# A change to a kernel

A Trainium2 kernel in Tile. Each change is traced through the code before it is run; then its result is given, and at the end why.

## The inputs

From the reference program:

~~~python
D_MODEL = 1024
BATCH = 1
SEQ = 1024
DEPTH = 2
GRID_W = 64
CTX_LEN = 256
N_EVEN = (DEPTH + 1) // 2
N_ODD = DEPTH // 2
D_FF = 4 * D_MODEL
N_MOD = 6
EPS = 1e-6
F32 = jnp.float32
MLA_HEADS = 8
MLA_NOPE = 64
MLA_ROPE = 32
MLA_V = 64
MLA_QK = MLA_NOPE + MLA_ROPE
MLA_Q_RANK = 3 * D_MODEL // 8
MLA_KV_RANK = D_MODEL // 4
ROPE_THETA = 10000.0
Q_BLOCK = 128
GLA_HEADS = 4
GLA_DK = 64
GLA_DV = 128
GLA_GATE_RANK = 16
GLA_GATE_NORM = 16.0
GLA_CHUNK = 64
GDN_HEADS = 8
GDN_DK = 64
GDN_DV = 128
GDN_CONV = 3
GDN_CHUNK = 64
EVEN_SPLITS = (MLA_Q_RANK, MLA_KV_RANK, MLA_ROPE,
               GLA_HEADS * GLA_DK, GLA_HEADS * GLA_DK, GLA_HEADS * GLA_DV, GLA_HEADS * GLA_DV,
               2 * GLA_GATE_RANK)
EVEN_IN = 2240
MIX_WIDTH = MLA_HEADS * MLA_V + GLA_HEADS * GLA_DV
GDN_QKV = 2 * GDN_HEADS * GDN_DK + GDN_HEADS * GDN_DV
ODD_SPLITS = (GDN_QKV, GDN_HEADS * GDN_DV, 2 * GDN_HEADS, 2 * GDN_HEADS)
ODD_IN = 3104
GDN_WIDTH = GDN_HEADS * GDN_DV
def setup_inputs(seed: int = 0) -> dict:
    key = jax.random.key(seed)
    ks = iter(jax.random.split(key, 40))
    nrm = lambda shape, scale: jax.random.normal(next(ks), shape, F32) * scale
    gain = lambda shape: 1.0 + 0.05 * jax.random.normal(next(ks), shape, F32)
    d = D_MODEL
    dt = jnp.exp(jax.random.uniform(next(ks), (N_ODD, 2, GDN_HEADS), F32, np.log(1e-3), np.log(1e-1)))
    return {
        "x": nrm((BATCH, SEQ, d), 1.0),
        "c": nrm((BATCH, d), 1.0),
        "ctx": nrm((BATCH, CTX_LEN, d), 1.0),
        "c_ctx": nrm((d,), 1.0),
        "ada_w": nrm((DEPTH, d, N_MOD * d), 0.5 * d ** -0.5),
        "ada_b": nrm((DEPTH, N_MOD * d), 0.02),
        "norm1_w": gain((DEPTH, d)),
        "norm2_w": gain((DEPTH, d)),
        "mlp_w1": nrm((DEPTH, d, D_FF), d ** -0.5),
        "mlp_w2": nrm((DEPTH, D_FF, d), D_FF ** -0.5),
        "even_w_in": nrm((N_EVEN, d, EVEN_IN), d ** -0.5),
        "mla_q_norm": gain((N_EVEN, MLA_Q_RANK)),
        "mla_w_uq": nrm((N_EVEN, MLA_Q_RANK, MLA_HEADS * MLA_QK), MLA_Q_RANK ** -0.5),
        "mla_kv_norm": gain((N_EVEN, MLA_KV_RANK)),
        "mla_w_ukv": nrm((N_EVEN, MLA_KV_RANK, MLA_HEADS * (MLA_NOPE + MLA_V)), MLA_KV_RANK ** -0.5),
        "gla_gate_up": nrm((N_EVEN, 2, GLA_GATE_RANK, GLA_HEADS * GLA_DK), GLA_GATE_RANK ** -0.5),
        "gla_gate_bias": nrm((N_EVEN, 2, GLA_HEADS * GLA_DK), 0.1),
        "gla_o_norm": gain((N_EVEN, GLA_DV)),
        "even_w_out": nrm((N_EVEN, MIX_WIDTH, d), MIX_WIDTH ** -0.5),
        "gdn_w_in": nrm((N_ODD, d, ODD_IN), d ** -0.5),
        "gdn_conv_w": nrm((N_ODD, GDN_CONV, GDN_QKV), GDN_CONV ** -0.5),
        "gdn_a_log": jnp.log(jax.random.uniform(next(ks), (N_ODD, 2, GDN_HEADS), F32, 1.0, 16.0)),
        "gdn_dt_bias": dt + jnp.log(-jnp.expm1(-dt)),
        "gdn_o_norm": gain((N_ODD, GDN_DV)),
        "gdn_w_out": nrm((N_ODD, GDN_WIDTH, d), GDN_WIDTH ** -0.5),
        "final_norm": gain((d,)),
    }
def setup_inputs(seed=0):
    import zlib
    import numpy as np
    out = dict(_drawn_inputs(seed))
    spreads = {}
    factors = {'ctx': 2.806,
     'c_ctx': 2.895,
     'mla_q_norm': 8.0,
     'mla_w_uq': 3.226,
     'mla_kv_norm': 8.0,
     'gla_gate_bias': 8.0,
     'gla_o_norm': 7.385,
     'gdn_o_norm': 27.253,
     'norm2_w': 3.581}
    for name, (base, spread) in spreads.items():
        noise = np.random.default_rng([zlib.crc32(name.encode()), seed]).standard_normal(out[name].shape)
        drawn = base * np.exp(spread * noise) if base else spread * noise
        out[name] = jnp.asarray(drawn.astype(out[name].dtype))
    for name, factor in factors.items():
        out[name] = (out[name] * factor).astype(out[name].dtype)
    return out
~~~

## The kernel

This version passes the check below. Parts that the changes do not touch are left out, as marked.

~~~python
from contextlib import ExitStack
import numpy as np
import concourse.bass as bass
import concourse.tile as tile
from concourse import mybir
from concourse._compat import with_exitstack
F32 = mybir.dt.float32
F32R = mybir.dt.float32r
I32 = mybir.dt.int32
AF = mybir.ActivationFunctionType
ALU = mybir.AluOpType
AX = mybir.AxisListType
PSUM = bass.MemoryType.PSUM
DRAM = bass.MemoryType.DRAM
D = 1024
KD = D // 128
LAT = 1024
CTX = 256
T = LAT + CTX
NT = T // 128
# ... lines 21 to 24 left out
BLOCKS = [(0, 512), (512, 512), (1024, 256)]
# ... lines 26 to 28 left out
def hybrid_backbone(ctx: ExitStack, tc: tile.TileContext, a, out, taps=None):
    nc = tc.nc
    taps = taps or {}
    V, S, G, PE = nc.vector, nc.scalar, nc.gpsimd, nc.tensor
    def pool(stack, name, bufs=1, **kw):
        return stack.enter_context(tc.tile_pool(name=name, bufs=bufs, reuse_waits="tile", **kw))
# ... lines 35 to 42 left out
    def after(ins, prev):
        if prev is not None:
            tc.add_manual_dep(ins.ins, prev.ins.name,
                              mybir.DependencyInfo(mybir.DependencyClass.NoSync, mybir.DependencyReason.DATA), reason="order")
        return ins
# ... lines 48 to 73 left out
    def lane(gen, weight=1.0, front=False):
        lanes.insert(0 if front else len(lanes), (gen, weight))
        return gen
    cc = const.tile([128, KD, 2], F32, name="cc")
    nc.sync.dma_start(out=cc, in_=a["cc"])
    ident = const.tile([128, 128], F32, name="ident")
# ... lines 80 to 87 left out
    S.activation(out=sc, in_=cc, func=AF.Silu)
# ... lines 89 to 92 left out
    def ada_lane(l, mods, cols, wpool, accpool, ppool, ptag, wait=1):
        nj = cols // 128
        for m in mods:
            for u in range(m * D // cols, (m + 1) * D // cols):
# ... lines 97 to 106 left out
                for _ in range(wait):
                    yield None
                pt = ppool.tile([128, nj, 2], F32, name="adat", tag=ptag)
                for j in range(nj):
                    for c in range(2):
                        PE.matmul(pt[:, j, c:c + 1], acc[c][:, j * 128:(j + 1) * 128], ones, start=True, stop=True)
                us = slice(u * nj, (u + 1) * nj)
                V.tensor_tensor(out=mod[l][:, us, :], in0=pt, in1=adab[:, l, us].unsqueeze(2).to_broadcast([128, nj, 2]), op=ALU.add)
# ... lines 115 to 117 left out
    def ada_first(m, half, wpool, ypool, ppool):
        u = 2 * m + half
        py = ppool.tile([128, 512], F32, name="py", tag="q")
# ... lines 121 to 125 left out
        V.tensor_copy(out=y[:2], in_=py[:2])
        pt = ppool.tile([128, 4, 2], F32, name="adat", tag="q")
        for j in range(4):
            PE.matmul(pt[:, j, :], y[:2, j * 128:(j + 1) * 128], ident[:2, :2], start=True, stop=True)
        us = slice(u * 4, u * 4 + 4)
        V.tensor_tensor(out=mod[0][:, us, :], in0=pt, in1=adab[:, 0, us].unsqueeze(2).to_broadcast([128, 4, 2]), op=ALU.add)
        if m == 1:
            ada_scales(0, 0, slice(4 * half, 4 * half + 4))
    def ada_scales(l, which, ks=slice(0, KD)):
# ... lines 135 to 138 left out
    def split(src, hi, lo, lo_eng, hi_scale=None):
        if hi_scale is None:
            S.copy(out=hi, in_=src)
# ... lines 142 to 144 left out
    def load_w(src, wp, n=1024, wbufs=None, eng=None, sp=None):
        st = (sp or wp).tile([128, n], F32, name="wst", tag="wst", **({"bufs": wbufs} if wbufs else {}))
        nc.sync.dma_start(out=st, in_=src)
        hi = wp.tile([128, n], F32R, name="whi", tag="whi")
# ... lines 149 to 151 left out
    def mm3(ps, hi_w, lo_w, hi_x, lo_x, first, last):
        PE.matmul(ps, hi_w, hi_x, start=first, stop=False)
        PE.matmul(ps, hi_w, lo_x, start=False, stop=False)
        PE.matmul(ps, lo_w, hi_x, start=False, stop=last)
# ... lines 156 to 165 left out
    def rsqrt_small(p, ssq, n, dim, gain=1.0):
        m, m2, t, y = (p.tile([128, n], F32, name=x, tag=x) for x in ("rs_m", "rs_m2", "rs_t", "rs_y"))
        s0 = p.tile([128, n], I32, name="rs_s", tag="rs_s")
        g2 = gain * gain
        V.tensor_scalar(out=m, in0=ssq, scalar1=-0.5 / (dim * g2), scalar2=-0.5 * EPS / g2, op0=ALU.mult, op1=ALU.add)
        V.tensor_scalar(out=s0, in0=m.bitcast(I32), scalar1=-0.5, scalar2=1597463007.0 - 2.0 ** 22 - 2.0 ** 30, op0=ALU.mult, op1=ALU.add)
        V.tensor_scalar(out=m2, in0=m, scalar1=3.375, scalar2=None, op0=ALU.mult)
        r = s0.bitcast(F32)
        V.tensor_tensor(out=t, in0=r, in1=r, op=ALU.mult)
        V.tensor_tensor(out=t, in0=t, in1=m, op=ALU.mult)
        V.scalar_tensor_tensor(out=t, in0=t, scalar=5.0 / 3.0, in1=t, op0=ALU.add, op1=ALU.mult)
        V.scalar_tensor_tensor(out=y, in0=t, scalar=1.25, in1=r, op0=ALU.add, op1=ALU.mult)
        V.tensor_tensor(out=t, in0=y, in1=y, op=ALU.mult)
        V.tensor_tensor(out=t, in0=t, in1=m2, op=ALU.mult)
        V.scalar_tensor_tensor(out=y, in0=t, scalar=2.25, in1=y, op0=ALU.add, op1=ALU.mult)
        return y
    def rsqrt_pool(p, ssq, n, dim):
        m, t, u, y = (p.tile([128, n], F32, name=x, tag=x) for x in ("rp_m", "rp_t", "rp_u", "rp_y"))
        s0 = p.tile([128, n], I32, name="rp_s", tag="rp_s")
        G.tensor_scalar(out=m, in0=ssq, scalar1=-0.5 / dim, scalar2=-0.5 * EPS, op0=ALU.mult, op1=ALU.add)
        G.tensor_scalar(out=s0, in0=m.bitcast(I32), scalar1=-0.5, scalar2=1597463007.0 - 2.0 ** 22 - 2.0 ** 30, op0=ALU.mult, op1=ALU.add)
        r = s0.bitcast(F32)
        for _ in range(3):
# ... lines 189 to 194 left out
    def stat_lane(hs, c0, n, tp, small, pp, ptag, dim, inc=False, engs=(V, G)):
        acc = []
        for i, h in enumerate(hs):
            sq = tp.tile([128, 512], F32, name="sq", tag="t")
            S.activation(out=sq[:, :n], in_=h[:, c0:c0 + n], func=AF.Square)
            if len(acc) < (1 if inc else 2) or (inc and i == len(hs) - 1):
                acc.append(sq)
# ... lines 202 to 205 left out
        for _ in range(2 if inc else 1):
# ... lines 207 to 209 left out
        last = None
        for t in range(nt):
            for i, x in enumerate(acc):
                last = after(PE.matmul(st[:, t:t + 1], x[:, t * 128:(t + 1) * 128], ones, start=(i == 0), stop=(i == len(acc) - 1)), last)
        r = rsqrt_small(small, st[:, :nt], nt, dim)
        yield 1.2
        return r
    def spread(r, nt, pp, ptag):
        rb = pp.tile([128, 512], F32, name="rb", tag=ptag)
        for t in range(nt):
            PE.matmul(rb[:, t * 128:(t + 1) * 128], r[:, t:t + 1].to_broadcast([128, 128]), ident, start=True, stop=True)
# ... lines 221 to 224 left out
    def norm_lane(hs, c0, n, A, B, dst, tp, small, pp, ptag, r=None, inc=False, rb=None, ks=range(KD)):
        c = 0 if c0 < LAT else 1
        if r is None and rb is None:
            r = yield from stat_lane(hs, c0, n, tp, small, pp, ptag, D, inc)
# ... lines 229 to 232 left out
        for k in ks:
            hi, lo = dst(k)
            t1 = tp.tile([128, 512], F32, name="nt1", tag="t")
            V.scalar_tensor_tensor(out=t1[:, :n], in0=hs[k][:, c0:c0 + n], scalar=A[:, k, c:c + 1], in1=rb[:, :n],
# ... lines 237 to 245 left out
    class Act:
        def __init__(self):
            self.t = {}
        def add(self, p, nm, blocks):
            for c0, n in blocks:
                self.t[c0] = (n, [p.tile([128, n], F32R, name=f"{nm}h{c0}_{k}") for k in range(KD)],
                              [p.tile([128, n], F32R, name=f"{nm}l{c0}_{k}") for k in range(KD)])
        def at(self, k, c0, n):
# ... lines 254 to 257 left out
    d_gs = [dram.tile([128, T], F32, name=f"d_gs{i}") for i in range(4)]
# ... lines 259 to 263 left out
    d_mix = [dram.tile([128, T], F32, name=f"d_mix{i}") for i in range(KD)]
# ... lines 265 to 267 left out
    keep = pool(e0, "keep", side="right")
    small_t = keep.tile([128, T], F32, name="small_t")
    cq = [keep.tile([128, T], F32, name=f"cq{i}") for i in range(3)]
    ckv = [keep.tile([128, T], F32, name=f"ckv{i}") for i in range(2)]
    ksm = pool(e0, "ksm", side="right")
    lssq = ksm.tile([128, 2, NT], F32, name="lssq")
    mn_w = const.tile([128, 5], F32, name="mn_w")
    nc.sync.dma_start(out=mn_w, in_=a["mla_nw"])
    gst = ExitStack()
    ADAW = 1.3
    gla = {}
    def gla_gates(g):
        for h in range(4):
            while h and ("kn", h - 1) not in gla:
                yield None
            ab = g.sb.tile([128, T], F32, name="gab")
            mn = g.sb.tile([128, T], F32, name="gmn")
            for (c0, n) in BLOCKS:
# ... lines 286 to 296 left out
            for z in range(2):
                p0 = slice(64 * z, 64 * z + 64)
                st = -1 if z else 1
                V.tensor_tensor_scan(out=b[p0, ::st], data0=g.cm[p0], data1=mn[p0, ::st],
                                     initial=0.0, op0=ALU.mult, op1=ALU.add)
                yield 1.4
            E_ = mn
            S.activation(out=E_, in_=b, func=AF.Exp, scale=1.0 / 16.0)
            S.activation(out=b, in_=b, func=AF.Exp, scale=-1.0 / 16.0)
            yield None
            while h and ("out", h - 1) not in gla:
                yield None
# ... lines 309 to 323 stand in the diff
                pt = g.pp.tile([128, 4, 128], F32, name="pt", tag="p")
                for i in range(m):
# ... lines 326 to 332 stand in the diff
        k = g.sb.tile([128, T], F32, name="gk")
        for z in range(2):
            nc.sync.dma_start(out=q[64 * z:64 * z + 64], in_=d_gq[h // 2][r0:r0 + 64, :])
            nc.sync.dma_start(out=k[64 * z:64 * z + 64], in_=d_gk[h // 2][r0:r0 + 64, :])
        v = g.sb.tile([128, NT, 128], F32, name="gvt")
# ... lines 338 to 432 stand in the diff
        g = Gla()
# ... lines 434 to 440 stand in the diff
        nc.sync.dma_start(out=g.gb, in_=a["gb"])
        g.on = gc.tile([128, 1], F32, name="gon")
        nc.sync.dma_start(out=g.on, in_=a["gla_on"])
        g.cm = gc.tile([128, T], F32, name="cm")
        G.memset(g.cm, 1.0)
        G.memset(g.cm[:, 0::64], 0.0)
        g.mk = gc.tile([128, 2, 128], F32, name="mk")
        nc.sync.dma_start(out=g.mk, in_=a["gmask"])
        gla_load(g, 0)
        lane(gla_gates(g), 2.0)
        lane(gla_main(g), 2.0)
    with ExitStack() as e1:
        ap_ = pool(e1, "a0")
# ... lines 454 to 460 stand in the diff
                for w, (_, dst) in zip(ws, chunks):
                    ps = pp.tile([128, 512], F32, name="ps", tag="p")
                    group(ps, n, KD, lambda k: colk(w, k), lambda k: a0.at(k, c0, n), rate, every)
                    dst(c0, n, ps)
                if between:
                    between(b)
        evp = pool(e1, "evd", 2)
        def to_dram(dst, func=None):
            def f(c0, n, ps):
# ... lines 470 to 476 left out
        def to_sb(dst):
            return lambda c0, n, ps: S.copy(out=dst[:, c0:c0 + n], in_=ps[:, :n])
        with ExitStack() as e2:
            xp = pool(e2, "x0")
            tmp = pool(e2, "tmp0", 5)
            small = pool(e2, "sm0", 2)
            xs = [xp.tile([128, T], F32, name=f"x{k}") for k in range(KD)]
            def load_x(b):
                c0, n = BLOCKS[b]
                for k in range(KD):
                    nc.sync.dma_start(out=xs[k][:, c0:c0 + n], in_=a["xT"][k * 128:(k + 1) * 128, c0:c0 + n])
            def norm0(b, **kw):
                c0, n = BLOCKS[b]
                return norm_lane(xs, c0, n, A1[0], mod[0][:, 0:8, :], lambda k: a0.at(k, c0, n), tmp, small, pp, "p", **kw)
            c0, n = BLOCKS[0]
            first = [(0, to_sb(small_t)), (1, to_dram(d_gq[0])), (3, to_dram(d_gk[0]))]
            pq = pool(e2, "ppq", 3, space=PSUM)
# ... lines 494 to 501 left out
            pss = [pp.tile([128, 512], F32, name="ps", tag="p") for _ in range(2)]
            for half in range(2):
# ... lines 504 to 510 left out
                for k in range(4 * half, 4 * half + 4):
                    for w, ps in zip(ws0, pss):
                        mm3(ps[:, :n], *colk(w, k), *a0.at(k, c0, n), k == 0, k == KD - 1)
            e3.close()
            wx = pool(e2, "wx", 1)
            ws0.append(load_w(a["ewT"][3], wx))
            for (_, dst), ps in zip(first, pss):
                dst(c0, n, ps)
            nl = lane(norm0(1, r=r1))
            dense0(first[2:], BLOCKS[:1], 0.8, 1.6, None, ws0[2:])
            complete(nl)
            lane(norm0(2))
            dense0(first, BLOCKS[1:2], 0.8, 1.6, None, ws0)
            drain()
            dense0(first, BLOCKS[2:], 0.8, 1.6, None, ws0)
        with ExitStack() as e2:
            aw = pool(e2, "aw1", 5, side="right")
            ac = pool(e2, "ac1", 2, side="right")
            ada = lane(ada_lane(0, (2, 3, 4), 512, aw, ac, pp, "p", 2), ADAW)
            wn = pool(e2, "wn0", 1)
            def dense_N(dst):
                his, los = [], []
                for q in range(4):
                    st = wp.tile([128, 1024], F32, name="wst", tag="wst")
# ... lines 535 to 538 left out
                    his.append(hi)
                    los.append(lo)
                for t in range(NT):
                    ps = pp.tile([128, 512], F32, name="ps", tag="p")
                    for k in range(KD):
                        hx, lx = a0.at(k, t * 128, 128)
# ... lines 545 to 550 left out
            dense0([(2, to_dram(d_gq[1]))], BLOCKS, 0.9)
            dense0([(4, to_dram(d_gk[1]))], BLOCKS, 0.9)
            def gv_out(t, ps):
                v = evp.tile([128, 512], F32, name="evt", tag="evt")
                S.copy(out=v, in_=ps)
# ... lines 556 to 559 left out
        def lat_stat(j, i, c0, n, sq):
            yield None
            t0, nt = c0 // 128, n // 128
# ... lines 563 to 565 left out
            dst = lssq[:, j, t0:t0 + nt]
# ... lines 567 to 571 left out
        def latent_lane(j, hs, w0, dim):
            yield None
            r = rsqrt_small(ksm, lssq[:, j], NT, dim)
            yield 1.5
            yield None
            for (c0, n) in BLOCKS:
                rb = pp.tile([128, 512], F32, name="ps", tag="p")
                for t in range(n // 128):
                    PE.matmul(rb[:, t * 128:(t + 1) * 128], r[:, c0 // 128 + t:c0 // 128 + t + 1].to_broadcast([128, 128]), ident,
                              start=True, stop=True)
                for i, x in enumerate(hs):
# ... lines 583 to 585 left out
        def latent(j, i, hs):
            def f(c0, n, ps):
                S.copy(out=hs[i][:, c0:c0 + n], in_=ps[:, :n])
                sq = evp.tile([128, 512], F32, name="evt", tag="evt")
                S.activation(out=sq[:, :n], in_=ps[:, :n], func=AF.Square)
                lane(lat_stat(j, i, c0, n, sq), front=True)
            dense0([((5, 8)[j] + i, f)], BLOCKS, 0.8, 1.6)
            if i == len(hs) - 1:
                pump(0.1)
                pump(0.1)
                lane(latent_lane(j, hs, (0, 3)[j], (384, 256)[j]))
# ... lines 597 to 609 stand in the diff
                nc.sync.dma_start(out=taps[nm][i], in_=dd[i])
    el = ExitStack()
    hip = pool(el, "hip")
    cqh = [hip.tile([128, T], F32R, name=f"cqh{i}") for i in range(3)]
    ckh = [hip.tile([128, T], F32R, name=f"ckh{i}") for i in range(2)]
    cql = [hip.tile([128, T], F32R, name=f"cql{i}") for i in range(3)]
    ckl = [hip.tile([128, T], F32R, name=f"ckl{i}") for i in range(2)]
    wp = pool(el, "wa", 2)
    def proj(m, nm, kt, xh, xl, w, pp, tag):
        hi, lo = w
        for (c0, n) in BLOCKS:
            ps = pp.tile([128, 512], F32, name="S", tag=tag)
            for k in range(kt):
                mm3(ps[:, :n], hi[:, k * 128:(k + 1) * 128], lo[:, k * 128:(k + 1) * 128],
                    xh[k][:, c0:c0 + n], xl[k][:, c0:c0 + n], k == 0, k == kt - 1)
            yield c0, n, ps[:, :n]
    with ExitStack() as e2:
        rp = pool(e2, "rope")
        cosT = rp.tile([128, LAT], F32, name="cosT")
        sinT = rp.tile([128, LAT], F32, name="sinT")
# ... lines 630 to 636 stand in the diff
                for i, x in enumerate(hs):
                    split(x[:, c0:c0 + n], hh[i][:, c0:c0 + n], hl[i][:, c0:c0 + n], (V, G)[i % 2])
        for (c0, n) in BLOCKS:
            cs = slice(c0, c0 + n)
            kp, k2 = (tmp.tile([32, 512], F32, name=x, bufs=1)[:, :n] for x in ("kp", "k2"))
            if c0 < LAT:
                V.tensor_tensor(out=kp, in0=small_t[0:32, cs], in1=cosT[0:32, cs], op=ALU.mult)
                V.tensor_tensor(out=k2, in0=small_t[32:64, cs], in1=sinT[32:64, cs], op=ALU.mult)
                G.tensor_tensor(out=kp, in0=kp, in1=k2, op=ALU.add)
            else:
                G.tensor_copy(out=kp, in_=small_t[0:32, cs])
            kph, kpl = (tmp.tile([32, 512], F32R, name=x, bufs=1)[:, :n] for x in ("kph", "kpl"))
            split(kp, kph, kpl, G)
            G.dma_start(out=d_kp[0][:, cs], in_=kph)
            G.dma_start(out=d_kp[1][:, cs], in_=kpl)
        for t in range(NT):
            ps = pp.tile([128, 512], F32, name="pv", tag="p")
            x0 = slice(t * 128, (t + 1) * 128)
# ... lines 655 to 660 left out
            S.copy(out=vo, in_=ps)
            nc.sync.dma_start(out=d_v[t * 128:(t + 1) * 128, :], in_=vo)
            pump(1.3)
        for g in range(2):
            wpe = [load_w(a["uq"][4 + g + 2 * i], wp, 384, eng=V) for i in range(2)]
            for (c0, n, p1), (_, _, p2) in zip(*(proj(0, "uq", 3, cqh, cql, w, pp, "p") for w in wpe)):
# ... lines 667 to 674 left out
                else:
                    S.copy(out=pef[:, :n], in_=p1)
# ... lines 677 to 683 left out
    gst.close()
    e0.close()
    ea = ExitStack()
    at = pool(ea, "at", side="right")
    Kh = [at.tile([97, T], F32R, name=f"Kh{i}") for i in range(3)]
    Kl = [at.tile([97, T], F32R, name=f"Kl{i}") for i in range(3)]
    Qh = [[at.tile([97, n], F32R, name=f"Qh{i}_{c0}") for c0, n in BLOCKS] for i in range(3)]
    Ql = [[at.tile([97, n], F32R, name=f"Ql{i}_{c0}") for c0, n in BLOCKS] for i in range(3)]
    Vh = [at.tile([128, NT, 128], F32R, name=f"Vh{i}") for i in range(3)]
    Vl = [at.tile([128, NT, 64], F32R, name=f"Vl{i}") for i in range(3)]
    identr = at.tile([128, 128], F32R, name="identr")
    S.copy(out=identr, in_=ident)
    for i in range(3):
        S.copy(out=Kh[i][96:97, :], in_=ident[96:97, 96:97].to_broadcast([1, T]))
        S.activation(out=Kl[i][96:97, :], in_=ident[96:97, 96:97].to_broadcast([1, T]), func=AF.Copy, scale=0.0)
        for q in Ql[i]:
            S.activation(out=q[96:97, :], in_=ident[96:97, 96:97].to_broadcast([1, q.shape[1]]), func=AF.Copy, scale=0.0)
        V.tensor_copy(out=Vh[i][:, :, 64:128], in_=ones.unsqueeze(1).to_broadcast([128, NT, 64]))
        G.dma_start(out=Kh[i][64:96, :], in_=d_kp[0])
        G.dma_start(out=Kl[i][64:96, :], in_=d_kp[1])
# ... lines 704 to 707 left out
    def stage_pools():
        apool = pool(act1_stack, "actA")
        mix.add(apool, "mx", BLOCKS[:1])
        wm[0] = pool(act1_stack, "wm", 3)
        lp[0] = pool(elp, "lo0", 3)
    def prep0(k, b, eng):
        c0, n = BLOCKS[b]
        x = lp[0].tile([128, 512], F32, name="mx_in")
        nc.sync.dma_start(out=x[:, :n], in_=d_mix[k][:, c0:c0 + n])
        if k < 4:
            r = lp[0].tile([128, 512], F32, name="mx_r", bufs=lp[1])
# ... lines 719 to 721 left out
        split(x[:, :n], *mix.at(k, c0, n), eng)
    with ExitStack() as e2:
        vp = pool(e2, "vp", 1, side="right")
        Pp = pool(e2, "Pp", 6, side="right")
        op_ = pool(e2, "op", 2, side="right")
        small = pool(e2, "sma", 4, side="right")
        ppS = pool(e2, "ppS", 5, space=PSUM)
        ppA = pool(e2, "ppA", 2, space=PSUM)
        ppR = pool(e2, "ppR", 1, space=PSUM)
        def pair_ops(m):
            sl = [(2 * m + i) % 3 for i in range(2)]
            wk, wq = load_w(a["ukvk"][m], wp, 256, eng=G if m else V), load_w(a["uq"][m], wp, 384, eng=G if m else V)
            vf = vp.tile([128, NT, 128], F32, name="vf")
# ... lines 735 to 754 left out
        def max_ops(hd, b):
            c0, n = BLOCKS[b]
            kb = BLOCKS if b < 2 else BLOCKS[2:]
# ... lines 758 to 769 left out
            for qt in range(n // 128):
                PE.matmul(pr[:, qt * 128:(qt + 1) * 128], mr[:, qt:qt + 1].to_broadcast([128, 128]), identr, start=True, stop=True)
            S.activation(out=qh[96:97, :], in_=pr[96:97, :n], func=AF.Copy, scale=-1.0)
            yield
        def pv(st):
            hd, b, j, last, ph, pl = st
            c0, n = BLOCKS[b]
# ... lines 777 to 780 left out
            PE.matmul(o[:, :n], vh[:, j, :], ph[:, :n], start=(j == (0 if b < 2 else NTL)), stop=False, skip_group_check=True)
            PE.matmul(o[0:64, :n], vl[:, j, :], ph[:, :n], start=False, stop=False, skip_group_check=True)
            PE.matmul(o[:, :n], vh[:, j, :], pl[:, :n], start=False, stop=last, skip_group_check=True)
            if last:
                ot = op_.tile([65, 512], F32, name="ot")
                S.copy(out=ot[:, :n], in_=o[0:65, :n])
                r0 = 64 * (hd % 2)
                nc.sync.dma_start(out=d_sum[hd:hd + 1, c0:c0 + n], in_=ot[64:65, :n])
                nc.sync.dma_start(out=d_mix[hd // 2][r0:r0 + 64, c0:c0 + n], in_=ot[0:64, :n])
                if hd % 2:
                    rcps.append(rcp_ops(hd // 2, c0, n))
        def rcp_ops(m, c0, n):
            w = n // 64
            sm = small.tile([128, 8], F32, name="sm")
            for i in range(2):
                nc.sync.dma_start(out=sm[64 * i:64 * i + 64, :w], in_=d_sum[2 * m + i, c0:c0 + n].rearrange("(q w) -> q w", w=w))
            for _ in range(3):
                yield
            sq = small.tile([128, 8], F32, name="sq")
            V.reciprocal(out=sq[:, :w], in_=sm[:, :w])
# ... lines 801 to 805 left out
        for hd in range(8):
            for b in range(3):
                ks = range(NT) if b < 2 else range(NTL, NT)
                steps += [(hd, b, j, j == NT - 1) for j in ks]
# ... lines 810 to 813 left out
        for _ in jobs:
            next(pj, None)
        jobs = []
        for hd, b, j, last in steps:
# ... lines 818 to 821 left out
            c0, n = BLOCKS[b]
            ps = ppS.tile([128, 512], F32, name="S", tag="S")
            ko = slice(j * 128, (j + 1) * 128)
# ... lines 825 to 829 left out
            if j % 2:
                S.copy(out=ph[:, :n], in_=P_[:, :n])
# ... lines 832 to 866 left out
    def out_proj(l, wname, passes, mix, prep, base, act, add, stack, wp, w, span, sp=None):
# ... lines 868 to 870 left out
        pp = pool(stack, "ppo", 3, space=PSUM)
# ... lines 872 to 874 left out
        for i, blks in enumerate(passes):
            stats = []
            todo = list(prep[i + 1]) if i + 1 < len(passes) else []
            cs = slice(blks[0][0], blks[-1][0] + blks[-1][1])
# ... lines 879 to 908 left out
    def mlp(l, blocks, tail_blocks, act, lanes_in, tail, wp, then=None):
        groups = [2] * 16 if then else [2] * 14 + [1, 3]
        ntok = blocks[-1][0] + blocks[-1][1]
        with ExitStack() as e1:
# ... lines 913 to 940 left out
            done = 0
            for g, ng in enumerate(groups):
                last = g == len(groups) - 1
# ... lines 944 to 1016 left out
    with ExitStack() as e1:
        pp = pool(e1, "pp1d", 4, space=PSUM)
# ... lines 1019 to 1027 left out
        with ExitStack() as e2:
# ... lines 1029 to 1064 left out
            def qk_lane(y, nt, gain, m, key):
                yield None
                nat = cv.tile([128, NT, 128], F32, name="nat", tag="nat")
                ssq = small.tile([128, NT, 2], F32, name="ssq")
                for t0 in range(0, nt, 4):
                    n = min(4, nt - t0)
                    pt = ptp.tile([128, 4, 128], F32, name="pt", tag="t")
# ... lines 1072 to 1088 left out
                for t0 in range(0, nt, 4):
                    n = min(4, nt - t0)
                    pt = ptp.tile([128, 4, 128], F32, name="pt", tag="t")
# ... lines 1092 to 1096 left out
            def v_lane(y, hh):
                yield None
                vn = cv.tile([128, NT, 128], F32, name="vn", tag="nat")
                for t0 in range(0, NT, 4):
                    n = min(4, NT - t0)
                    pt = ptp.tile([128, 4, 128], F32, name="pt", tag="t")
# ... lines 1103 to 1124 left out
            beta, nbeta, gcum, eg, bek, ge, neg = (gate_tile(x) for x in ("beta", "nbeta", "gcum", "eg", "bek", "ge", "neg"))
# ... lines 1126 to 1128 left out
            for c0 in range(0, NC, 10):
# ... lines 1130 to 1133 left out
                for hp_ in range(2):
                    rr = slice(64 * hp_, 64 * hp_ + 64)
# ... lines 1136 to 1172 left out
            def decay_lane():
                for s, m in enumerate(sets):
# ... lines 1175 to 1177 left out
                    for z in range(2):
# ... lines 1179 to 1185 left out
                        for i in range(2):
                            pG = ptp.tile([128, 8, 64], F32, name="pG", tag="t")
                            PE.matmul(pG, tri[:, 2, :], R[:, 8 * i:8 * i + 8].rearrange("p h f -> p (h f)"), start=True, stop=True)
                            if m < 4:
                                gi = g_[:, 8 * i:8 * i + 8].unsqueeze(2).to_broadcast([128, 8, 64])
                                V.tensor_tensor(out=Nm[:, z, 8 * i:8 * i + 8], in0=pG, in1=gi, op=ALU.subtract)
                            else:
                                gi = g_[:, 2 * i:2 * i + 2].unsqueeze(3).to_broadcast([128, 2, 4, 64])
# ... lines 1194 to 1217 left out
            def inv_lane():
                for m in sets:
# ... lines 1220 to 1222 left out
                    def prod(j, dst):
                        for i in range(2):
                            pk = ptp.tile([128, 8, 64], F32, name="pk", tag="t")
                            for c in range(8):
                                for hp_ in range(2):
                                    rr = slice(64 * hp_, 64 * hp_ + 64)
# ... lines 1229 to 1327 left out
        def window(name, n, i, engs):
            w = wpools[i].tile([128, 4, n, 128], F32, name=name)
            for hp_ in range(2):
                rr, cc_ = slice(64 * hp_, 64 * hp_ + 64), slice(64 - 64 * hp_, 128 - 64 * hp_)
# ... lines 1332 to 1341 left out
        def load_x(n=99):
            while xorder and xfree and n:
# ... lines 1344 to 1346 left out
                cs = slice(4 * w, 4 * w + 4)
                for hp_ in range(2):
                    rr = slice(64 * hp_, 64 * hp_ + 64)
# ... lines 1350 to 1353 left out
        def load_y(m, z, w):
# ... lines 1355 to 1357 left out
            cs = slice(4 * w, 4 * w + 4)
            k = slice(0, 2) if w < 4 else 0
            for hp_ in range(2):
                rr = slice(64 * hp_, 64 * hp_ + 64)
# ... lines 1362 to 1397 left out
    def prep1(m, g, gl, ptp):
        p0 = (512, 0, 256, 768)[g]
        g1 = [gl.tile([128, 256], F32, name="g1l") for _ in range(2)]
# ... lines 1401 to 1403 left out
        pt = ptp.tile([128, 4, 128], F32, name="pt", tag="pt")
# ... lines 1405 to 1418 left out
    with ExitStack() as e1:
# ... lines 1420 to 1425 left out
        xfree.extend(xwindow(1, j, (G, G)) for j in range(2))
# ... lines 1427 to 1429 left out
        def scan_round(items, prev):
            pa = [ps_.tile([128, 3, 128], F32, name="pa", tag="pa") for _ in items]
# ... lines 1432 to 1476 left out
                        V.scalar_tensor_tensor(out=S2, in0=it["S"], scalar=ge[it["s1"]], in1=pS[it["i"]], op0=ALU.mult, op1=ALU.add)
# ... lines 1478 to 1577 left out
def prep(inputs):
# ... lines 1579 to 1594 left out
    cq, ckv, kpe, gq, gk, gv, gg, gl = (w[:, o[i]:o[i + 1]] for i in range(8))
# ... lines 1596 to 1613 left out
    cs = np.repeat(np.cos(ang)[:, :, None, :], 2, 2).reshape(LAT, 32)
# ... lines 1615 to 1627 left out
    sm = np.concatenate([w[:, 3072:3104], np.zeros((D, 96), f)], 1)
# ... lines 1629 to 1651 left out
~~~

## The check

Each version is built for the chip and then run in the instruction-level simulator with its race detector on. The run must end, and the outputs must be finite and agree with the reference within bounds. A version can fail by a data race, a semaphore race, a deadlock, NaN or inf, wrong values, a read of memory that it has not written, or a refusal by the build. The simulator fills memory that was never written with NaN and refuses most reads of bytes that still belong to an earlier tile. Tile gives a tile its slot at its first write; tiles of one tag take their slots in the order in which the code first writes them, while other ready work may be reordered; a deadlock over slots is found when the kernel is built.

## Change 1, to the kernel above

~~~diff
--- before.py
+++ after.py
@@ -309,15 +309,18 @@
             ge = g.sm.tile([128, 20], F32, name="gge")
             V.tensor_copy(out=ge[0:64], in_=E_[0:64, 63::64])
             V.tensor_copy(out=ge[64:128], in_=E_[64:128, 0::64])
+            gi = g.sm.tile([128, 20], F32, name="ggi")
+            V.tensor_copy(out=gi[0:64, 0:4], in_=ge[0:64, 16:20])
+            V.tensor_copy(out=gi[0:64, 4:20], in_=ge[0:64, 0:16])
+            V.tensor_copy(out=gi[64:128], in_=ge[64:128, ::-1])
             q, k, v = gla["load", h]
             V.scalar_tensor_tensor(out=q, in0=q, scalar=0.125, in1=E_, op0=ALU.mult, op1=ALU.mult)
             V.tensor_tensor(out=k, in0=k, in1=b, op=ALU.mult)
+            gla["qk", h] = True
             yield 3.0
             V.tensor_tensor(out=b.rearrange("p (c i) -> p c i", i=64), in0=k.rearrange("p (c i) -> p c i", i=64),
                             in1=ge.unsqueeze(2).to_broadcast([128, 20, 64]), op=ALU.mult)
             yield 1.4
-            while h and ("done", h - 1) not in gla:
-                yield None
             kn = g.sb.tile([128, NT, 128], F32, name="gkn", tag="gkn")
             for t0 in (0, 4, 8):
                 m = min(4, NT - t0)
@@ -326,7 +329,7 @@
                     PE.transpose(pt[:, i, :], b[:, (t0 + i) * 128:(t0 + i + 1) * 128], ident)
                 S.copy(out=kn[:, t0:t0 + m, :], in_=pt[:, :m, :])
                 yield 0.6
-            gla["kn", h] = (ge, kn)
+            gla["kn", h] = (gi, kn)
     def gla_load(g, h):
         r0 = 64 * (h % 2)
         q = g.sb.tile([128, T], F32, name="gq")
@@ -338,95 +341,91 @@
         nc.sync.dma_start(out=v, in_=d_gv[:, h * 128:(h + 1) * 128].rearrange("(t p) d -> p t d", p=128))
         gla["load", h] = (q, k, v)
     def gla_main(g):
-        f_order = list(range(16, 20)) + list(range(16))
-        b_order = list(range(19, 15, -1)) + list(range(15, -1, -1))
+        od = [list(range(16, 20)) + list(range(16)), list(range(19, -1, -1))]
+        step = [[o.index(c) for c in range(20)] for o in od]
         for h in range(4):
+            while ("qk", h) not in gla:
+                yield None
+            qd, ki, v = gla["load", h]
+            A_ = g.sb.tile([128, NT, 128], F32, name="gA")
+            for t0 in (0, 4, 8):
+                m = min(4, NT - t0)
+                tb = g.sb.tile([128, 4, 128], F32, name="gtb", tag="gtb", bufs=3)
+                pa = [g.pp.tile([128, 4, 128], F32, name="pa", tag="p") for _ in range(2)]
+                for i in range(m):
+                    for z in range(2):
+                        tt = slice((t0 + i) * 128, (t0 + i + 1) * 128)
+                        PE.matmul(pa[z][:, i, :], ki[64 * z:64 * z + 64, tt], qd[64 * z:64 * z + 64, tt], start=True, stop=True)
+                for z in range(2):
+                    V.tensor_tensor(out=tb[:, :m] if z else A_[:, t0:t0 + m, :], in0=pa[z][:, :m, :],
+                                    in1=g.mk[:, z:z + 1, :].to_broadcast([128, m, 128]), op=ALU.mult)
+                G.tensor_tensor(out=A_[:, t0:t0 + m, :], in0=A_[:, t0:t0 + m, :], in1=tb[:, :m], op=ALU.add)
+                yield 1.4
             while ("kn", h) not in gla:
                 yield None
-            ge, kn = gla["kn", h]
-            qd, ki, v = gla["load", h]
+            gi, kn = gla["kn", h]
             stt = g.sb.tile([128, 20, 128], F32, name="gst")
-            G.memset(stt[0:64, f_order[0], :], 0.0)
-            G.memset(stt[64:128, b_order[0], :], 0.0)
-            for t0 in (0, 4, 8):
-                m = min(4, NT - t0)
-                for z in range(2):
-                    pk = g.pp.tile([128, 4, 128], F32, name="pk", tag="p")
-                    for i in range(m):
-                        PE.matmul(pk[:, i, :], kn[64 * z:64 * z + 64, t0 + i, :], v[64 * z:64 * z + 64, t0 + i, :], start=True, stop=True)
-                    for p0, od in ((0, f_order), (64, b_order)):
-                        runs = []
-                        for i in range(m):
-                            at = od.index(2 * (t0 + i) + z)
-                            if at < 19:
-                                if runs and od[at + 1] == runs[-1][1][-1] + 2:
-                                    runs[-1][1].append(od[at + 1])
-                                else:
-                                    runs.append((i, [od[at + 1]]))
-                        for i, cs in runs:
-                            S.copy(out=stt[p0:p0 + 64, cs[0]:cs[-1] + 1:2, :], in_=pk[p0:p0 + 64, i:i + len(cs), :])
-                    yield 0.9
-            A_ = g.sb.tile([128, NT, 128], F32, name="gA")
-            def scores(t0):
-                m = min(4, NT - t0)
-                tb = g.sb.tile([128, 4, 128], F32, name="gtb", bufs=2)
-                for z in range(2):
-                    pa = g.pp.tile([128, 4, 128], F32, name="pa", tag="p")
-                    for i in range(m):
-                        tt = slice((t0 + i) * 128, (t0 + i + 1) * 128)
-                        PE.matmul(pa[:, i, :], ki[64 * z:64 * z + 64, tt], qd[64 * z:64 * z + 64, tt], start=True, stop=True)
-                    V.tensor_tensor(out=tb[:, :m] if z else A_[:, t0:t0 + m, :], in0=pa[:, :m, :],
-                                    in1=g.mk[:, z:z + 1, :].to_broadcast([128, m, 128]), op=ALU.mult)
-                G.tensor_tensor(out=A_[:, t0:t0 + m, :], in0=A_[:, t0:t0 + m, :], in1=tb[:, :m], op=ALU.add)
-            yield None
-            for i in range(19):
-                for p0, od in ((0, f_order), (64, b_order)):
-                    c, c2 = od[i], od[i + 1]
-                    if i:
-                        V.scalar_tensor_tensor(out=stt[p0:p0 + 64, c2, :], in0=stt[p0:p0 + 64, c, :], scalar=ge[p0:p0 + 64, c:c + 1],
-                                               in1=stt[p0:p0 + 64, c2, :], op0=ALU.mult, op1=ALU.add)
-                yield 0.4
-                if i % 6 == 3 and i < 16:
-                    scores(4 * (i // 6))
-                    yield 1.1
-            o = kn
+            G.memset(stt[:, 0, :], 0.0)
+            for s0 in (0, 8, 16):
+                pk = [g.pp.tile([128, 4, 128], F32, name="pk", tag="p") for _ in range(2)]
+                n = min(8, 19 - s0)
+                for i in range(n):
+                    for d in range(2):
+                        t, z = divmod(od[d][s0 + i], 2)
+                        PE.matmul(pk[i % 2][64 * d:64 * d + 64, i // 2, :], kn[64 * z:64 * z + 64, t, 64 * d:64 * d + 64],
+                                  v[64 * z:64 * z + 64, t, :], start=True, stop=True, tile_position=(64 * z, 64 * d))
+                for i in range(n):
+                    s = s0 + i
+                    V.scalar_tensor_tensor(out=stt[:, s + 1, :], in0=stt[:, s, :], scalar=gi[:, s:s + 1], in1=pk[i % 2][:, i // 2, :],
+                                           op0=ALU.mult, op1=ALU.add)
+                    if i % 4 == 3:
+                        yield 1.4
+            while h and ("done", h - 1) not in gla:
+                yield None
+            o = g.sb.tile([128, NT, 128], F32, name="go")
             ssq = g.sm.tile([128, NT], F32, name="gssq")
             yield None
-            for t0 in (0, 4, 8):
+            for t0 in (8, 0, 4):
                 m = min(4, NT - t0)
-                po = g.pp.tile([128, 4, 128], F32, name="po", tag="p")
+                po = [g.pp.tile([128, 4, 128], F32, name="po", tag="p") for _ in range(2)]
                 last = None
                 for i in range(m):
-                    t = t0 + i
                     for z in range(2):
-                        c = 2 * t + z
-                        last = after(PE.matmul(po[64 * z:64 * z + 64, i, :], qd[:, c * 64:(c + 1) * 64], stt[:, c, :], start=True,
-                                               stop=False, tile_position=(0, 64 * z), skip_group_check=True), last)
-                    last = after(PE.matmul(po[:, i, :], A_[:, t, :], v[:, t, :], start=False, stop=True, skip_group_check=True), last)
-                S.copy(out=o[:, t0:t0 + m, :], in_=po[:, :m, :])
-                tb = g.sb.tile([128, 4, 128], F32, name="gtb", bufs=2)
+                        for d in range(2):
+                            c, rr = 2 * (t0 + i) + (z ^ d), slice(64 * d, 64 * d + 64)
+                            zz = slice(64 * (z ^ d), 64 * (z ^ d) + 64)
+                            last = after(PE.matmul(po[d][zz, i, :], qd[rr, c * 64:(c + 1) * 64], stt[rr, step[d][c], :], start=d == 1 or i == 0,
+                                                   stop=d == 1, tile_position=(64 * d, zz.start), skip_group_check=True), last)
+                for i in range(m):
+                    last = after(PE.matmul(po[0][:, i, :], A_[:, t0 + i, :], v[:, t0 + i, :], start=False, stop=True, skip_group_check=True), last)
+                S.copy(out=o[:, t0:t0 + m, :], in_=po[1][:, :m, :])
+                V.tensor_tensor(out=o[:, t0:t0 + m, :], in0=po[0][:, :m, :], in1=o[:, t0:t0 + m, :], op=ALU.add)
+                tb = g.sb.tile([128, 4, 128], F32, name="gtb", tag="gtb", bufs=3)
                 G.tensor_tensor(out=tb[:, :m], in0=o[:, t0:t0 + m, :], in1=o[:, t0:t0 + m, :], op=ALU.mult)
                 V.tensor_reduce(out=ssq[:, t0:t0 + m], in_=tb[:, :m], axis=AX.X, op=ALU.add)
                 yield 1.2
             gla["out", h] = True
             if h < 3:
                 gla_load(g, h + 1)
-            r = rsqrt_small(g.sm, ssq, NT, 128)
-            V.tensor_tensor(out=o, in0=o, in1=r.unsqueeze(2).to_broadcast([128, NT, 128]), op=ALU.mult)
-            yield 2.8
+            lane(gla_tail(g, h, o, ssq), 2.0)
+            yield 0.1
+    def gla_tail(g, h, o, ssq):
+        r = rsqrt_small(g.sm, ssq, NT, 128)
+        V.tensor_tensor(out=o, in0=o, in1=r.unsqueeze(2).to_broadcast([128, NT, 128]), op=ALU.mult)
+        yield 2.8
+        yield None
+        while ("gs", h) not in gla:
             yield None
-            while ("gs", h) not in gla:
-                yield None
-            for (c0, n) in BLOCKS:
-                gs = g.sb.tile([128, 512], F32, name="gs", bufs=2)
-                nc.sync.dma_start(out=gs[:, :n], in_=d_gs[h][:, c0:c0 + n])
-                pt = g.pp.tile([128, 512], F32, name="pt", tag="p")
-                for i in range(n // 128):
-                    PE.transpose(pt[:, i * 128:(i + 1) * 128], o[:, c0 // 128 + i, :], ident)
-                V.scalar_tensor_tensor(out=gs[:, :n], in0=pt[:, :n], scalar=g.on, in1=gs[:, :n], op0=ALU.mult, op1=ALU.mult)
-                nc.sync.dma_start(out=d_mix[4 + h][:, c0:c0 + n], in_=gs[:, :n])
-                yield 0.7
-            gla["done", h] = True
+        for (c0, n) in BLOCKS:
+            gs = g.sb.tile([128, 512], F32, name="gs", tag="gtb", bufs=3)
+            nc.sync.dma_start(out=gs[:, :n], in_=d_gs[h][:, c0:c0 + n])
+            pt = g.pp.tile([128, 512], F32, name="pt", tag="p")
+            for i in range(n // 128):
+                PE.transpose(pt[:, i * 128:(i + 1) * 128], o[:, c0 // 128 + i, :], ident)
+            V.scalar_tensor_tensor(out=gs[:, :n], in0=pt[:, :n], scalar=g.on, in1=gs[:, :n], op0=ALU.mult, op1=ALU.mult)
+            nc.sync.dma_start(out=d_mix[4 + h][:, c0:c0 + n], in_=gs[:, :n])
+            yield 0.7
+        gla["done", h] = True
     class Gla:
         pass
     def gla_start():
@@ -434,7 +433,7 @@
         gc = pool(gst, "gc", side="right")
         g.sb = pool(gst, "g1", side="right")
         g.sm = pool(gst, "gsm", 2, side="right")
-        g.pp = pool(gst, "gpp", 3, space=PSUM, side="right")
+        g.pp = pool(gst, "gpp", 4, space=PSUM, side="right")
         g.gu = gc.tile([128, 4, 128], F32, name="gu")
         nc.sync.dma_start(out=g.gu[64:96], in_=a["gu"])
         g.gb = gc.tile([128, 4], F32, name="gb")
@@ -454,7 +453,7 @@
         a0 = Act()
         a0.add(ap_, "a0", BLOCKS)
         wp = pool(e1, "w0", 2)
-        pp = pool(e1, "pp1", 5, space=PSUM)
+        pp = pool(e1, "pp1", 4, space=PSUM)
         def dense0(chunks, blocks, rate=0.6, every=1e9, between=None, ws=None):
             ws = ws or [load_w(a["ewT"][m], wp) for m, _ in chunks]
             for b, (c0, n) in enumerate(blocks):
@@ -597,13 +596,8 @@
         for i in range(4):
             dense0([(10 + i, to_dram(d_gs[i], AF.Silu))], BLOCKS, 0.8, 1.6)
             gla["gs", i] = True
-            if i == 0:
-                latent(1, 0, ckv)
-                latent(1, 1, ckv)
-                latent(0, 0, cq)
-            if i == 1:
-                latent(0, 1, cq)
-                latent(0, 2, cq)
+            for j, c, hs in (((1, 0, ckv),), ((1, 1, ckv),), ((0, 0, cq), (0, 1, cq), (0, 2, cq)), ())[i]:
+                latent(j, c, hs)
     if "gq" in taps:
         for nm, dd in (("gq", d_gq), ("gk", d_gk)):
             for i in range(2):
@@ -630,7 +624,7 @@
         nc.scalar.dma_start(out=cosT, in_=a["cosT"])
         nc.scalar.dma_start(out=sinT, in_=a["sinT"])
         tmp = pool(e2, "tmpq", 2)
-        pp = pool(e2, "ppq", 5, space=PSUM)
+        pp = pool(e2, "ppq", 4, space=PSUM)
         wv = [load_w(a["ukvv"][:, k * 512:(k + 1) * 512], wp, 512) for k in range(2)]
         for hs, hh, hl in ((ckv, ckh, ckl), (cq, cqh, cql)):
             for (c0, n) in BLOCKS:
~~~

### Trace

1. Hunks in order.
   - Gates: adds `gi` (`g.sm`, [128, 20], 2 bufs) and the flag `gla["qk", h]`; drops the wait on `("done", h - 1)` before `gkn`; passes `gi` instead of `ge`.
   - `gla_main`: scores move ahead of the states. `pk` becomes a pair of banks with 64x64 tiles, and `stt` is indexed by step instead of chunk.
   - Outputs: `go` is a new tag, `po` becomes a pair of banks, and `gs` joins tag `gtb` (3 bufs).
   - The tail becomes a generator, `gla_tail`, added with `lane` inside `gla_main`.
   - PSUM: `gpp` 3 to 4, `pp1` 5 to 4, the later `ppq` 5 to 4.
   - `latent` calls are spread over i = 0, 1, 2.

2. Is `gi` correct? For d=0, `od[0]` is 16..19, 0..15. `gi[0:64, 0:4]` takes `ge` 16..19 and `gi[0:64, 4:20]` takes 0..15. For d=1, `od[1]` is 19..0 and `gi[64:128]` is `ge[64:128, ::-1]`. All 20 columns on all 128 partitions are written before `kn` is published. Operands are SBUF on VectorE. Closed.

3. State recurrence by hand.
   - s=0: `stt[:, 0, :]` is memset on all partitions, so `stt[:, 1]` = 0·gi + pk, where pk holds chunk 16 (d=0) and chunk 19 (d=1).
   - s=8: column 8 of `gi` is `ge` of chunk 4 on the low half and chunk 11 on the high half; pk for s0=8, i=0 is the same two chunks.
   - s0=16: n = min(8, 3) = 3, so s runs 16..18 and the last write is slot 19. `pk[0]` columns 0 and 1 and `pk[1]` column 0 are written and are exactly those read.
   - The stationary `kn[64z.., t, 64d:64d+64]` selects direction d's features of chunk 2t+z, and `b` was already multiplied by `ge`, as in the old recurrence. The output reads `stt[rr, step[d][c]]`, the state before chunk c. Values agree. One PSUM input per VectorE instruction. Closed.

4. Do two row tiles collide in a `pk` bank? The Trainium skill's PSUM page reports `PSUM_COLLISION` for TensorE writes from different row tiles into one bank and quadrant, and quotes the vendor as forbidding different row tiles in one bank at once. s0 is even, so for d=0 z = i%2 and for d=1 z = 1 - i%2. Bank `pk[0]` therefore gets row tile 0 on partitions 0-63 and row tile 64 on partitions 64-127; `pk[1]` gets the mirror. Per bank and quadrant, only one row tile ever writes, for i = 0, 2, 4, 6 alike. Under the measured quadrant rule this is clean; under the vendor's per-bank wording it stays a residual risk. The parity split removes the measured case.

5. `pa` and `po`. `pa[z]` has row tile 64z alone. `po[d]` gets row tile 64d alone, then `po[0]` gets the full-height `A_` matmuls, queued behind by `after`. Those use rows that overlap row tile 0, so they are not a second disjoint row tile.
   - Flags in `po[0]`: at i=0, d=0 the two outputs on partitions 0-63 and 64-127 each carry start=True and clear their own two quadrants. At i=1..3, start=False meets clear bits in new columns and overwrites. The `A_` matmul then finds set bits in its column and adds.
   - In `po[1]` every write carries start=True. That clears bits but keeps data, as the PSUM page says, and nothing accumulates there.
   - For t0=8, m=2, and only columns 0 and 1 are copied and added. S copies `po[1]` to `o`, then V adds `po[0]`; separate banks, tracked. Closed.

6. Slots with one buffer, after the removed `done` wait.
   - `gkn`: the gates of h+1 still wait on `("out", h)` before `ge`. All `pk` reads of `kn` of h precede that flag in code order, and `o` no longer shares the tile.
   - `go`: main waits on `("done", h - 1)`, set after the tail's last transpose of the previous `o`.
   - `gA`: `qk` of h+1 comes after `out` of h, when the last reads of `A_` are already issued.
   - `gq`/`gk`/`gvt`: reloaded by `gla_load` after `out`, in the same step, before the gates can look up `("load", h+1)`.
   - `gab`/`gmn`: guarded as before by `("kn", h - 1)`.
   Each new first write depends only on reads already issued. Closed.

7. `gtb`, 3 bufs: each `tb` is consumed before the next yield, and each `gs` gets load, VectorE product and store before its yield. The tail yields with none left unissued, so no cycle of slots forms. The load follows the flag `("gs", h)`, set after `dense0` issued the `d_gs[h]` stores.

8. PSUM count. In e1, 4 + 4 = 8 banks. In the x0 scope, `pp1` 4 plus `ppq` 3 is 7. The rope scope is 4 + 4 = 8. Does `gpp` starve? A `pk` pair survives the yield at i%4 == 3, leaving two slots for the gates and tail, whose visible tiles are evacuated before yielding. `pp1` with 4: `pss` holds 2, leaving 2. Lines 494 to 510 are left out; nothing printed needs a fifth.

9. SBUF: `go` adds 5120 bytes, `gtb` grows by 2048, the separate `gs` frees 4096, and `gi` is small. Net about 3 KiB; the total cannot be formed.

10. Generators: does the tail run? `lane` inserts at the end of `lanes` from inside a running lane. The pump is in left-out lines 48 to 73, so this cannot be settled. Main needs `done` of h-1, the tail needs `gs`, and `dense0` sets `gs` without waiting on lanes, so there is no cyclic wait.

11. `latent` moves: `ckv` finishes at i=1 and `cq` at i=2. The latent lane of `cq` now has only the i=3 `dense0` to run in before e1 closes `pp`; before the change it had two. Could it remain unfinished, with the split then reading unnormalised `cq`? No complete call is printed after the loop. Its visible work is nine tiles over three blocks, against three blocks of eight k steps at 0.8. The pump's weighting is unseen, so this stays possible but is not shown.

12. Forecast: the arithmetic, bits, slots and banks close. The riskiest new access is the pair of row tiles in one `pk` bank, closed by `pk[i % 2]` keeping one row tile per quadrant. The pacing of `latent_lane` and the per-bank wording are what remain. A pass is the likelier result.

Verdict before the run: it passes the check (chance of passing: 66 in 100).

### Result

The version passed the check. It also gave the right result on a Trainium2 chip.

## Why change 1 passed

A near version deadlocked:

~~~text
DeadlockException: Deadlock detected!
Tile go_2596 (needed by I-2623, InstTensorCopy from kernel.py::402) is waiting for a slot of tag 'go' (without tag= or offset=, a tile's tag is its name) of pool 'g1' (bufs=1); all of that tag's slots are held by go_2282.
Tile pa_2721 (needed by I-2723, InstMatmult from kernel.py::358) is waiting for a slot of tag 'p' of pool 'gpp' (bufs=3); all of that tag's slots are held by po_2612, po_2627, po_2652.
Tile whi_4767 (needed by I-4769, InstTensorCopy from kernel.py::141) is waiting for a slot of tag 'whi' (without tag= or offset=, a tile's tag is its name) of pool 'wa' (bufs=2); all of that tag's slots are held by whi_4224, whi_4761.
[cut]
~~~

From that version to this one (the hunks that bear on the fault; 3 others are left out):

~~~diff
--- before.py
+++ after.py
@@ -381,4 +381,6 @@
                     if i % 4 == 3:
                         yield 1.4
+            while h and ("done", h - 1) not in gla:
+                yield None
             o = g.sb.tile([128, NT, 128], F32, name="go")
             ssq = g.sm.tile([128, NT], F32, name="gssq")
@@ -386,19 +388,17 @@
             for t0 in (8, 0, 4):
                 m = min(4, NT - t0)
-                po = g.pp.tile([128, 4, 128], F32, name="po", tag="p")
+                po = [g.pp.tile([128, 4, 128], F32, name="po", tag="p") for _ in range(2)]
                 last = None
-                def states(d):
-                    nonlocal last
-                    rr = slice(64 * d, 64 * d + 64)
-                    for i in range(m):
-                        for z in range(2):
-                            c = 2 * (t0 + i) + z
-                            last = after(PE.matmul(po[64 * z:64 * z + 64, i, :], qd[rr, c * 64:(c + 1) * 64], stt[rr, step[d][c], :],
-                                                   start=d == 0, stop=False, tile_position=(64 * d, 64 * z), skip_group_check=True), last)
-                states(0)
                 for i in range(m):
-                    last = after(PE.matmul(po[:, i, :], A_[:, t0 + i, :], v[:, t0 + i, :], start=False, stop=False, skip_group_check=True), last)
-                states(1)
-                S.copy(out=o[:, t0:t0 + m, :], in_=po[:, :m, :])
+                    for z in range(2):
+                        for d in range(2):
+                            c, rr = 2 * (t0 + i) + (z ^ d), slice(64 * d, 64 * d + 64)
+                            zz = slice(64 * (z ^ d), 64 * (z ^ d) + 64)
+                            last = after(PE.matmul(po[d][zz, i, :], qd[rr, c * 64:(c + 1) * 64], stt[rr, step[d][c], :], start=d == 1 or i == 0,
+                                                   stop=d == 1, tile_position=(64 * d, zz.start), skip_group_check=True), last)
+                for i in range(m):
+                    last = after(PE.matmul(po[0][:, i, :], A_[:, t0 + i, :], v[:, t0 + i, :], start=False, stop=True, skip_group_check=True), last)
+                S.copy(out=o[:, t0:t0 + m, :], in_=po[1][:, :m, :])
+                V.tensor_tensor(out=o[:, t0:t0 + m, :], in0=po[0][:, :m, :], in1=o[:, t0:t0 + m, :], op=ALU.add)
                 tb = g.sb.tile([128, 4, 128], F32, name="gtb", tag="gtb", bufs=3)
                 G.tensor_tensor(out=tb[:, :m], in0=o[:, t0:t0 + m, :], in1=o[:, t0:t0 + m, :], op=ALU.mult)
@@ -426,4 +426,5 @@
             nc.sync.dma_start(out=d_mix[4 + h][:, c0:c0 + n], in_=gs[:, :n])
             yield 0.7
+        gla["done", h] = True
     class Gla:
         pass
@@ -433,5 +434,5 @@
         g.sb = pool(gst, "g1", side="right")
         g.sm = pool(gst, "gsm", 2, side="right")
-        g.pp = pool(gst, "gpp", 3, space=PSUM, side="right")
+        g.pp = pool(gst, "gpp", 4, space=PSUM, side="right")
         g.gu = gc.tile([128, 4, 128], F32, name="gu")
         nc.sync.dma_start(out=g.gu[64:96], in_=a["gu"])
~~~

`go` has one slot in `g1`. A head's `go` is last read by the transposes in `gla_tail`, a separate lane that may idle on `while ("gs", h) not in gla:`. The line that keeps this right is `while h and ("done", h - 1) not in gla:` directly before `o = g.sb.tile(..., name="go")`, together with `gla["done", h] = True` at the tail's end. The previous head's tail is therefore issued in full, in code order, before the next `po` tiles and the next write to `go`.

The near version lacks both lines. Its message shows `go_2596`, needed by the `InstTensorCopy` I-2623, waiting for `go_2282`. All three `gpp` slots are held by `po_2612`, `po_2627`, `po_2652`, and `pa_2721` queues behind them. Likely these are one head's three `po`, which can be freed only by copies into `go_2596`. The tail's `pt`, on the same tag `p`, then cannot get a slot to read `go_2282`. The deciding rule is stated under The check: tiles of one tag are first written in code order. The message gives the holders; its printed part does not name the tail's `pt`.

The old kernel was protected by `o = kn` with the `done` wait before `gkn`. The fourth `gpp` buffer and the `po` pair came in the same step; no run shown has either without the wait.

The trace in hindsight. The forecast was right. Step 6 decided it: its `go` item names the `("done", h - 1)` wait and the tail's last transpose. Two details are off: step 8 calls lines 494 to 510 left out, though lines 502 and 503, with `pss`, are printed, and step 10 has `dense0` set the `gs` flag, which the loop sets after the `dense0` call.

Step 12 ranked the `pk` row tiles as riskiest; the near run puts the danger at `go`. Recounts hold: the `po` pair and `pa` pair against four buffers, 4 + 4 banks, and 5120 + 2048 − 4096 = 3072 bytes plus 192 for `gi`.

Steps 8, 10 and 11 rested partly on left-out lines. The pass settles, for this build, step 11's doubt about the `cq` lane and step 10's about the tail running. The chip's right result shows no harm from the two row tiles in one `pk` bank, though it does not decide the vendor's per-bank wording in general.

To carry over. When the last reads of a single-buffer tile move into another lane, check that those reads are issued, in code order, before the next tile of that tag is first written, as by awaiting a flag set after them, and that those reads need no PSUM tag which the waiting side has already filled.
